# A change to a kernel

A Trainium2 kernel in raw Bass. Each change is traced through the code before it is run; then its result is given, and at the end why.

## The inputs

From the reference program:

~~~python
D_MODEL = 1024
BATCH = 1
SEQ = 512
DEPTH = 2
DEC_BATCH = 8
DEC_SEQ = 8
PAST_LEN = 1024
PAGE_SIZE = 128
N_A_LAYERS = DEPTH // 2
N_B_LAYERS = DEPTH - N_A_LAYERS
D_FF = 2816
CONV_WIDTH = 31
CONV_INNER = D_MODEL
GROUPS = ((128, 1), (512, 4), (2048, 16))
N_GROUPS = 3
HEADS_PER_GROUP = 8
HEAD_DIM = 64
ATTN_WIDTH = HEADS_PER_GROUP * HEAD_DIM
Q_WIDTH = N_GROUPS * ATTN_WIDTH
KV_WIDTH = N_GROUPS * 2 * ATTN_WIDTH
N_BUCKETS = 32
MAX_DISTANCE = 2048
QBLOCK = 128
EPS = 1e-6
NEG_INF = -1e30
kernel_name = "yoco_conformer_dilated_attn_step"
_drawn_inputs = setup_inputs
def setup_inputs(seed: int = 0) -> dict:
    key = jax.random.key(seed)
    ks = jax.random.split(key, 24)
    def nrm(k, shape, scale):
        return jax.random.normal(k, shape, jnp.float32) * scale
    def buf(w):
        return min(w, PAST_LEN)
    kvshape = (2, HEADS_PER_GROUP, HEAD_DIM)
    return {
        "x_prompt": nrm(ks[0], (BATCH, SEQ, D_MODEL), 1.0),
        "x_sample": nrm(ks[1], (DEC_BATCH, DEC_SEQ, D_MODEL), 1.0),
        "state_conv": nrm(ks[2], (N_A_LAYERS, DEC_BATCH, CONV_WIDTH - 1, CONV_INNER), 0.5),
        "cache_kv_w128": nrm(ks[3], (DEC_BATCH, buf(GROUPS[0][0])) + kvshape, 1.0),
        "cache_kv_w512": nrm(ks[4], (DEC_BATCH, buf(GROUPS[1][0])) + kvshape, 1.0),
        "cache_kv_w2048": nrm(ks[5], (DEC_BATCH, buf(GROUPS[2][0])) + kvshape, 1.0),
        "norms": 1.0 + nrm(ks[6], (DEPTH, 3, D_MODEL), 0.02),
        "ffn_w_in": nrm(ks[7], (DEPTH, 2, D_MODEL, 2 * D_FF), D_MODEL ** -0.5),
        "ffn_w_out": nrm(ks[8], (DEPTH, 2, D_FF, D_MODEL), D_FF ** -0.5),
        "conv_w_pw1": nrm(ks[9], (N_A_LAYERS, D_MODEL, 2 * CONV_INNER), D_MODEL ** -0.5),
        "conv_b_pw1": nrm(ks[10], (N_A_LAYERS, 2 * CONV_INNER), 0.02),
        "conv_w_dw": nrm(ks[11], (N_A_LAYERS, CONV_WIDTH, CONV_INNER), CONV_WIDTH ** -0.5),
        "conv_b_dw": nrm(ks[12], (N_A_LAYERS, CONV_INNER), 0.02),
        "conv_ln_g": 1.0 + nrm(ks[13], (N_A_LAYERS, CONV_INNER), 0.02),
        "conv_ln_b": nrm(ks[14], (N_A_LAYERS, CONV_INNER), 0.02),
        "conv_w_pw2": nrm(ks[15], (N_A_LAYERS, CONV_INNER, D_MODEL), CONV_INNER ** -0.5),
        "conv_b_pw2": nrm(ks[16], (N_A_LAYERS, D_MODEL), 0.02),
        "norm_kv": 1.0 + nrm(ks[17], (D_MODEL,), 0.02),
        "w_kv": nrm(ks[18], (D_MODEL, KV_WIDTH), D_MODEL ** -0.5),
        "attn_w_q": nrm(ks[19], (N_B_LAYERS, D_MODEL, Q_WIDTH), D_MODEL ** -0.5),
        "attn_w_o": nrm(ks[20], (N_B_LAYERS, ATTN_WIDTH, D_MODEL), ATTN_WIDTH ** -0.5),
        "rel_bias": nrm(ks[21], (N_BUCKETS, N_GROUPS * HEADS_PER_GROUP), 0.5),
        "norm_final": 1.0 + nrm(ks[22], (D_MODEL,), 0.02),
    }
def setup_inputs(seed=0):
    import zlib
    import numpy as np
    out = dict(_drawn_inputs(seed))
    spreads = {}
    factors = {'conv_ln_g': 4.029,
     'conv_ln_b': 4.637,
     'conv_b_pw2': 2.859,
     'norm_kv': 8.162,
     'norm_final': 8.045}
    for name, (base, spread) in spreads.items():
        noise = np.random.default_rng([zlib.crc32(name.encode()), seed]).standard_normal(out[name].shape)
        drawn = base * np.exp(spread * noise) if base else spread * noise
        out[name] = __import__('jax').numpy.asarray(drawn.astype(out[name].dtype))
    for name, factor in factors.items():
        out[name] = (out[name] * factor).astype(out[name].dtype)
    return out
~~~

## The kernel

This version passes the check below. Parts that the changes do not touch are left out, as marked.

~~~python
import concourse.bass as bass
from concourse import mybir
import numpy as np
f32, f32r = mybir.dt.float32, mybir.dt.float32r
ALU, ACT, AX = mybir.AluOpType, mybir.ActivationFunctionType, mybir.AxisListType
P = 128
D, FF, SEQ, NB, NT = 1024, 2816, 512, 8, 8
SMP = NB * NT
TOK = SEQ + SMP
HALF = TOK // 2
KD, KF = D // P, FF // P
CW = 31
# ... lines 13 to 15 left out
HEADS, HD, AW = 8, 64, 512
# ... lines 17 to 21 left out
TT = 5
# ... lines 23 to 30 left out
_W_PHASES = ("pw1", "pw2", "kv", "q", "wo")
CHUNKS = dict(pw1=16, pw2=8, kv=24, q=12, wo=4)
SIZE = {ph: 8 * P for ph in _W_PHASES}
MTILES = dict(pw1=16, pw2=0, kv=0, q=12, wo=0)
CB = {ph: sum(CHUNKS[x] for x in _W_PHASES[:n]) for n, ph in enumerate(_W_PHASES)}
MB = {ph: sum(MTILES[x] for x in _W_PHASES[:n]) for n, ph in enumerate(_W_PHASES)}
NEXT_SIZE = dict.fromkeys(_W_PHASES)
NEXT_SIZE["pw1"] = SIZE["pw2"]
# ... lines 39 to 46 stand in the diff
        if u + 1 < NU:
            order += [("A1", 1), ("A2", 1)] if u == 0 else [("A3", u + 1)]
# ... lines 49 to 55 stand in the diff
        order += [(x, u) for x in ("P1", "P2", "P4", "P6", "P7", "P5", "P3")]
    return {what: q + 1 for q, what in enumerate(order)}
def load_table():
    count, place = [0, 0, 0], {}
    for n in range(4):
        for t in range(SEGS * (NU + KD)):
            g, j = divmod(t, NU + KD)
            slot = (t + 2) % 3
# ... lines 64 to 74 stand in the diff
    return (SEGS * n + g) * NU + u + 1
def out_no(n, g, m):
    return (SEGS * n + g) * KD + m + 1
def term_no(n, p, x):
    base = 3 * (KD // 2) * n
    if n == 2:
        return base + (2 * p + x if x < 3 else KD + p + 1)
    return base + 3 * p + x
# ... lines 83 to 132 left out
def turn_table():
    order = [(("kp", 0, g), "act") for g in range(3)]
# ... lines 135 to 145 left out
    count, place = dict(act=0, dve=0), {}
    for q, (what, engine) in enumerate(order):
        count[engine] += 1
        place[what] = (q, engine, count[engine])
# ... lines 150 to 153 left out
        self.engine, self.sem, self.n, self.i, self.per = engine, sem, 0, None, 0
# ... lines 155 to 157 left out
    def wait(self, back=0):
        at = self.n - back
# ... lines 160 to 165 left out
def trunk_program(nc, I, O):
    sb0 = (nc.sbuf_usable_end - nc.sbuf_bytes_remaining + 63) // 64 * 64
    at = [sb0]
    def place(name, shape, dt=f32):
        t = nc.alloc_sbuf_tensor_at(name, shape, dt, offset=at[0])
        at[0] += (int(np.prod(shape[1:])) * 4 + 31) // 32 * 32
        return t
# ... lines 173 to 178 left out
    rstd = place("rstd", [P, 2, HALF])
    par = place("par", [P, KD, NPAR])
    ident = place("ident", [P, P])
    ones = place("ones", [P, P])
# ... lines 183 to 185 left out
    eps = place("eps", [P, 1])
    rstdT = place("rstdT", [P, 8])
    keep = at[0]
    at[0] = rstd_at
    hSa = place("hSa", [P, 4, P], f32r)
    at[0] = ta_at
    hSb = place("hSb", [P, 4, P], f32r)
    at[0] = keep
# ... lines 194 to 197 left out
        at[0] = A0
# ... lines 199 to 201 left out
    A_END = nc.sbuf_usable_end
    at[0] = w_at
    wst = place("wst", [P, 4, 8 * P])
    at[0] = w_at + 10 * BLK * 4
    wHL = place("wHL", [P, 2, 2, 8 * P], f32r)
    wH, wL = wHL[:, :, 0, :], wHL[:, :, 1, :]
    at[0] = w_at + 4 * BLK * 4
    hlA = place("hlA", [P, 3, 2, BLK], f32r)
    at[0] = w_at + 4 * BLK * 4
    oWA = place("oWA", [P, 2 * NU * P], f32r)
    RAW = 10
    at[0] = w_at + RAW * BLK * 4
# ... lines 214 to 217 left out
    at[0] = A0
    oWB = place("oWB", [P, 2 * NU * P], f32r)
    oW = (oWA, oWB)
    at[0] = A0 + 12 * BLK * 4
    tE = place("tE", [P, 3, KD // 2, 2, HALF], f32r)
# ... lines 223 to 228 stand in the diff
    def terms(skip, many, some):
        at[0] = C0_ + skip
        got = place(f"hM{many}{skip}", [P, many, 4, HALF]), place(f"hW{some}{skip}", [P, some, 4, HALF])
        assert at[0] <= A_END
        return got
    at[0] = C0_
# ... lines 235 to 243 left out
    at[0] = c_at
    cH, cL = place("cH", [P, KD, 2, HALF], f32r), place("cL", [P, KD, 2, HALF], f32r)
    at[0] = c_at
    uV, dW = place("uV", [P, 2, 4, VW]), place("dW", [P, 2, 4, NS, 32])
    assert at[0] <= c_at + 2 * KD * TOK * 4
    at[0] = A0
    cst = place("cst", [SMP, 2, D])
    at[0] = A0 + 2 * D * 4
    Rsb, sbias0 = place("Rsb", [24, R_LEN]), place("sbias0", [P, SC])
    at[0] = sb0 + KD * TOK * 4
# ... lines 254 to 257 left out
    at[0] = C0_
# ... lines 259 to 262 left out
    at[0] = C0_
# ... lines 264 to 268 left out
    at[0] = H0
# ... lines 270 to 281 left out
    at[0] = H0
    yg, yst = place("yg", [P, KD, 2, HALF]), place("yst", [P, 2, D])
    assert at[0] <= H0 + 2 * KD * TOK * 4
    ps = nc.alloc_psum_tensor("ps", [P, 8, 512], f32)
# ... lines 286 to 289 left out
    def tokens(t, k=None):
        return (t[:] if k is None else tile(t, k)).rearrange("p a b -> p (a b)")
# ... lines 292 to 302 left out
    kvs = nc.dram_tensor("kvs", (TOK, 6 * AW), f32, kind="Internal").ap()
    kvs3 = kvs.rearrange("t (g x) -> (t g) x", g=3)
    names = """par_in x_in0 x_in1 bias_in st_in rvec_out sbd_out sbias_in kv_out0 kv_out1 kv_copy cache_copy
# ... lines 306 to 312 stand in the diff
        b_in0 b_in1 t_mm t_act t_dve s_mm sm_ready p_ready dn_ready pn_ready pv_mm o_evac kc_in0 kc_in1 kc_in2
        vc_in0 vc_in1 yg_ready yt y_ready dve_self act_self pool_self""".split()
    S = {n: nc.alloc_semaphore(n) for n in names}
# ... lines 316 to 320 left out
    XV = dict(ffn0_in=0, ffn0=1, pw1=2, ffn1_in=3, ffn1=4, kv=5, ffn2_in=5, ffn2=6, q=7, ffn3_in=8, ffn3=9, final=10)
    SQ = dict(ffn0_in=1, pw1=2, ffn1_in=3, kv=4, ffn2_in=4, q=5, ffn3_in=6, final=7)
    GAIN = dict(ffn0_in=NORM, pw1=NORM + 1, ffn1_in=NORM + 2, kv=NORM_KV, ffn2_in=NORM + 3, q=NORM + 4,
                ffn3_in=NORM + 5, final=NORM_F)
# ... lines 325 to 330 stand in the diff
    def parts(what, n, g, u, x):
        r = slot_row(n, g, u)
        if what[0] == "A":
            a, b = {"A1": (0, 1), "A2": (1, 3), "A3": (0, 3)}[what]
# ... lines 335 to 362 left out
        if ph in ("pw2", "q"):
# ... lines 364 to 368 left out
    def _(sp):
        xp = I["x_prompt"][0].rearrange("(k p) n -> p k n", p=P)
        xs = I["x_sample"].rearrange("b t n -> (b t) n")
        def x_half(h):
            cols = slice(h * (D // 2), (h + 1) * (D // 2))
# ... lines 374 to 385 left out
        def chunk(ph, i, s, first=False):
# ... lines 387 to 425 left out
        def stream(ph, start=0):
# ... lines 427 to 591 left out
    def _(pool):
# ... lines 593 to 619 left out
        shift_cache(0, ph="pw1", start=1)
# ... lines 621 to 656 left out
        for n in range(6):
            pool.wait_ge(S["kv_evac"], 5 * n + 10)
            cols = slice(n * AW, (n + 1) * AW)
# ... lines 660 to 664 left out
        for g in range(3):
            keep = min(WIN[g], SEQ)
            cols = slice(2 * g * AW, 2 * (g + 1) * AW)
# ... lines 668 to 671 left out
        shift_cache(1, ph="ffn2", start=7, every=17)
# ... lines 673 to 683 left out
    def _(act):
        me = Steps(act, S["act_self"])
        def split_high(c, s, size):
# ... lines 687 to 693 left out
            nc.scalar.copy(wH[:, s % 2, 0:size], wst[:, s, 0:size]).then_inc(S["w_h"], 1)
        def gain_high(ph, k):
            act.wait_ge(S["x_ready"], KD * XV[ph] + k + 1)
            g = column(k, GAIN[ph])
            if ph == "final":
                nc.scalar.mul(tokens(yg, k), tokens(xT, k), g).then_inc(S["yg_ready"], 1)
            else:
                nc.scalar.mul(tokens(hH, k), tokens(xT, k), g).then_inc(S["h_h"], 1)
        def square(ph, k):
            n = SQ[ph] - 1
            act.wait_ge(S["x_ready"], KD * XV[ph] + k + 1)
            if k > 1:
# ... lines 706 to 714 stand in the diff
                                 ).then_inc(S["stdT_ready"], 1)
        def term_high(n, p, k):
            hM, hW = TERMS[n]
            m, w = p % hM.shape[1], p % hW.shape[1]
            ph = f"ffn{n}_in"
            act.wait_ge(S["x_ready"], KD * XV[ph] + 2 * p + k + 1)
            if k == 0 and p >= hW.shape[1]:
                act.wait_ge(S["t_ready"], term_no(n, p - hW.shape[1], 2))
            if k == 1 and p >= hM.shape[1]:
                act.wait_ge(S["t_ready"], term_no(n, p - hM.shape[1], 3))
            o = hW[:, w, 0:4:3] if k == 0 else hM[:, m, 0:3:2]
            nc.scalar.mul(o, xT[:, 2 * p + k], column(2 * p + k, GAIN[ph])).then_inc(S["t_x"], 1)
# ... lines 727 to 730 left out
        def unit_high(n, g, what, u):
            if u:
                users = {"A1": ("P1",), "A2": ("P2", "P4"), "A3": ("P1", "P2", "P4"), "SA": ("P6", "P7"),
                         "SB": ("P5", "P3")}[what]
                act.wait_ge(S["f_mm"], max(product_no(n, g, x, u - 1) for x in users))
            elif g:
                act.wait_ge(S["fo_mm"], out_no(n, 0, KD - 2 if what[0] == "A" else KD - 1))
            if what[0] == "A":
                slot, count = LOAD[n, g, u]
                act.wait_ge(S[f"f_in{slot}"], count)
            else:
                act.wait_ge(S["sums"], 3 * (unit_no(n, g, u) - 1) + (2 if what == "SA" else 3))
            o, a = parts(what, n, g, u, 0)
            nc.scalar.copy(o, a).then_inc(S["f_h"], 1)
        def out_high(n, g, m):
            if m >= KD:
                return
            if m == 0:
                act.wait_ge(S["f_mm"], product_no(n, g, "P4", NU - 1))
            elif m == 1:
                act.wait_ge(S["f_mm"], product_no(n, g, "P3", NU - 1))
            else:
                act.wait_ge(S["fo_mm"], out_no(n, g, m - 2))
            slot, count = LOAD[n, g, NU + m]
# ... lines 755 to 762 stand in the diff
                act.wait_ge(S["silu_in"], unit_no(n, g, u))
                nc.scalar.activation(ta[:], ta[:], ACT.Silu).then_inc(S["silu_done"], 1)
            def act_high(u):
                act.wait_ge(S["act_in"], unit_no(n, g, u))
                nc.scalar.copy(actH[:, u], tb[:]).then_inc(S["act_h"], 1)
            for u in range(NU):
# ... lines 769 to 783 stand in the diff
                        unit_high(n, g, "A3", u + 1)
                    else:
# ... lines 786 to 791 stand in the diff
        def outputs(n, g):
            for m in range(KD):
                out_high(n, g, m + 2)
                if g == 1:
                    if m >= KD - 2 and AFTER[n] != "final":
                        c = m - (KD - 2)
                        act.wait_ge(S["f_ready"], split_no(n, 1, "out", KD - 1))
# ... lines 799 to 817 left out
        def conv_out(n):
# ... lines 819 to 837 left out
        for n in range(3):
            a, b = n * 512, min(R_LEN, (n + 1) * 512)
            nc.scalar.mul(Rsb[:, a:b], ps[0:24, 4 + n, 0:b - a], -1.0).then_inc(S["b_ev"], 1)
# ... lines 841 to 848 left out
        for k in range(KD):
            act.wait_ge(S["ln_in"], k + 1)
            me.mark(nc.scalar.activation(cT[:, k], cT[:, k], ACT.Silu, scale=par[:, k:k + 1, LN_G],
                                         bias=par[:, k:k + 1, LN_B]))
            me.wait()
            nc.scalar.copy(cH[:, k], cT[:, k]).then_inc(S["h_h"], 1)
# ... lines 855 to 865 stand in the diff
            for x in ((1,), (2, 3))[k]:
                term_split_high(1, p, x)
            if m == 2:
# ... lines 869 to 874 stand in the diff
        for x in range(2):
            for src, c in ((hH, 0), (hL, SMP)):
                nx = nc.scalar.copy(hS[x][:, :, c:c + SMP], src[:, 4 * x:4 * x + 4, 1, HALF - SMP:HALF].bitcast(f32))
            nx.then_inc(S["hs_ready"], 1)
        for n in range(6):
            for s in range(4):
# ... lines 881 to 886 stand in the diff
                    if n >= 2:
                        act.wait_ge(S[f"kv_out{n % 2}"], 32 * (n // 2))
                    nc.scalar.mul(kvst[0:SMP, n % 2, 4, :], ps[SMP:P, 4, :], rstdT[SMP:P, 4:5]).then_inc(S["kv_low"], 1)
            if 1 <= n < 5:
                for k in range(2):
# ... lines 892 to 899 stand in the diff
        act.wait_ge(S["kv_out0"], 16 * 6)
        act.wait_ge(S["kv_out1"], 16 * 6)
        feed_forward(2)
        std("q")
# ... lines 904 to 944 left out
        for c in range(2):
            split_high(CB["wo"] + c, c, SIZE["wo"])
        act.wait_ge(S["t_dve"], TURN["o", NB - 1][2])
# ... lines 948 to 964 stand in the diff
    def _(dve):
        me = Steps(dve, S["dve_self"])
        def split_low(c, s, size):
            if size is None:
                return
            dve.wait_ge(S["w_h"], c + 1)
            nc.vector.tensor_tensor(wL[:, s % 2, 0:size], wst[:, s, 0:size], wH[:, s % 2, 0:size].bitcast(f32),
                                    ALU.subtract).then_inc(S["w_ready"], 1)
# ... lines 973 to 982 left out
        def invert_std(ph):
            dve.wait_ge(S["std_ready"], ROUND[ph])
            me.mark(nc.vector.reciprocal(rstd[:], rstd[:]))
            me.wait()
# ... lines 987 to 1013 left out
            nc.vector.tensor_tensor(o, a, h.bitcast(f32), ALU.subtract).then_inc(S["t_ready"], 1)
        def unit_low(n, g, what, u):
            dve.wait_ge(S["f_h"], split_no(n, g, what, u))
            o, a = parts(what, n, g, u, 1)
            h, _ = parts(what, n, g, u, 0)
            nc.vector.tensor_tensor(o, a, h.bitcast(f32), ALU.subtract).then_inc(S["f_ready"], 1)
# ... lines 1020 to 1025 left out
            nc.vector.tensor_tensor(o, a, h.bitcast(f32), ALU.subtract).then_inc(S["f_ready"], 1)
        def sums_1_3(n, g, u):
# ... lines 1028 to 1032 left out
            elif n:
                ph = ("", "pw2", "kv", "wo")[n]
                dve.wait_ge(S["w_ready"], CB[ph] + CHUNKS[ph] - 2)
# ... lines 1036 to 1039 left out
        def sum_2(n, g, u):
            dve.wait_ge(S["sums"], 3 * (unit_no(n, g, u) - 1) + 1)
            nc.vector.tensor_tensor(blk[:, 0], blk[:, slot_row(n, g, u)], blk[:, 2], ALU.subtract
                                    ).then_inc(S["sums"], 1)
        def sum_4(n, g, u):
            dve.wait_ge(S["sums"], 3 * (unit_no(n, g, u) - 1) + 2)
            nc.vector.tensor_tensor(blk[:, 3], blk[:, slot_row(n, g, u) + 2], blk[:, 0], ALU.subtract
                                    ).then_inc(S["sums"], 1)
        def units_sums(n, g):
# ... lines 1049 to 1056 stand in the diff
            def sums_of_first(u):
                no = unit_no(n, g, u)
                dve.wait_ge(S["f_mm"], max(product_no(n, g, "P2", u), product_no(n, g, "P6", u)))
                dve.wait_ge(S["p1_copied"], no)
                nc.vector.tensor_tensor(cs[:, 1:3], ps[:, B["P6"]:B["P2"] + 1, 0:HALF],
                                        cs[:, 0:1].broadcast_to([P, 2, HALF]), ALU.add).then_inc(S["c11_out"], 1)
            def sums_of_second(u):
                no = unit_no(n, g, u)
                dve.wait_ge(S["f_mm"], max(product_no(n, g, "P7", u), product_no(n, g, "P5", u)))
                dve.wait_ge(S["c11_out"], no)
                nc.vector.tensor_tensor(cs[:, 4:6], ps[:, B["P7"]:B["P5"] + 1, 0:HALF],
                                        cs[:, 1:2].broadcast_to([P, 2, HALF]), ALU.add).then_inc(S["u34_out"], 1)
            def up_sums(u):
                dve.wait_ge(S["f_mm"], product_no(n, g, "P4", u))
                dve.wait_ge(S["u34_out"], unit_no(n, g, u))
                nc.vector.tensor_tensor(tb[:, ::-1], ps[:, B["P5"]:B["P4"] + 1, 0:HALF],
                                        cs[:, 4:5].broadcast_to([P, 2, HALF]), ALU.add).then_inc(S["c22_out"], 1)
            def gate_sum(u):
                no = unit_no(n, g, u)
                dve.wait_ge(S["f_mm"], product_no(n, g, "P3", u))
# ... lines 1077 to 1083 stand in the diff
                dve.wait_ge(S["silu_done"], unit_no(n, g, u))
                nc.vector.tensor_tensor(tb[:], ta[:], tb[:], ALU.mult).then_inc(S["act_in"], 1)
            def act_low(u):
                dve.wait_ge(S["act_h"], unit_no(n, g, u))
                nc.vector.tensor_tensor(actL[:, u], tb[:], actH[:, u].bitcast(f32), ALU.subtract
                                        ).then_inc(S["act_ready"], 1)
            for u in range(NU):
# ... lines 1091 to 1099 stand in the diff
                    sums_1_3(n, g, u + 1)
                    sum_2(n, g, u + 1)
# ... lines 1102 to 1115 stand in the diff
                    else:
                        out_low(n, g, 0)
                    sums_of_first(u)
                    if more:
                        unit_low(n, g, "SA", u + 1)
# ... lines 1121 to 1126 stand in the diff
        def outputs(n, g):
            for m in range(KD):
                if g == 0 and m == KD - 3:
                    units_sums(n, 1)
# ... lines 1131 to 1134 left out
                if m >= 2:
                    dve.wait_ge(S["x_ready"], KD * XV[f"ffn{n}" if g == 0 else AFTER[n]] + m - 1)
# ... lines 1137 to 1142 left out
                nc.vector.tensor_tensor(xT[:, m], xT[:, m], px[m % 2], ALU.add).then_inc(S["x_ready"], 1)
# ... lines 1144 to 1162 left out
            nc.vector.tensor_copy(o[:, SEQ:TOK], ps[:, 2 * p + 1, 0:SMP]).then_inc(S["x_ready"], 1)
# ... lines 1164 to 1245 left out
        for k in range(KD):
            nc.vector.tensor_tensor(cT[:, k], cT[:, k], rstd[:], ALU.mult).then_inc(S["ln_in"], 1)
            if k:
                low_of("pw2", cL, cT, cH, k - 1)
        low_of("pw2", cL, cT, cH, KD - 1)
        for m in range(KD):
# ... lines 1252 to 1265 stand in the diff
                c = 4 * n + s + 2
                if n == 0 and s == 2:
# ... lines 1268 to 1273 stand in the diff
                    dve.wait_ge(S["pe_chunk"], CB["kv"] + 4 * n + 4)
                    for t in range(4):
                        nc.vector.tensor_scalar(kvst[:, n % 2, t, :], ps[:, t, :], rstdT[:, t:t + 1], None, ALU.mult
                                                ).then_inc(S["kv_evac"], 1)
                    dve.wait_ge(S["kv_low"], n + 1)
                    nc.vector.scalar_tensor_tensor(kvst[0:SMP, n % 2, 4, :], ps[0:SMP, 4, :], rstdT[0:SMP, 4:5],
                                                   kvst[0:SMP, n % 2, 4, :], ALU.mult, ALU.add).then_inc(S["kv_evac"], 1)
                split_low(CB["kv"] + c, c % 4, SIZE["kv"] if c < 24 else NEXT_SIZE["kv"])
            if 1 <= n < 5:
                for k in range(2):
                    term_sums(2, n - 1, k)
                for x in (1, 2):
# ... lines 1286 to 1292 stand in the diff
        invert_std("q")
        me.mark(nc.vector.tensor_scalar(rstd[:], rstd[:], -HD ** -0.5, None, ALU.mult))
        me.wait()
        for c in range(12):
            split_low(CB["q"] + c + 2, (c + 2) % 4, SIZE["q"] if c < 10 else None)
            dve.wait_ge(S["pe_chunk"], CB["q"] + c + 1)
# ... lines 1299 to 1363 left out
        for s in range(-1, UNITS + 3):
# ... lines 1365 to 1375 left out
            if 0 <= s - 1 < UNITS:
                dve.wait_ge(S["p_ready"], s)
                n = 2 if prompt_unit(s - 1) else 1
                nc.vector.reciprocal(inv[:, s - 1, 0:n], den[:, s - 1, 0:n]).then_inc(S["dn_ready"], 1)
# ... lines 1380 to 1382 left out
        for c in range(2):
            split_low(CB["wo"] + c, c, SIZE["wo"])
        dve.wait_ge(S["o_evac"], UNITS)
# ... lines 1386 to 1404 stand in the diff
        me.wait()
        for t in range(TT):
            r = P if t < 4 else SMP
# ... lines 1408 to 1410 left out
            nc.vector.tensor_scalar(yst[0:r, t % 2, :], ps[0:r, 2 * (t % 2):2 * (t % 2) + 2, :].rearrange(
                "p a b -> p (a b)"), rstdT[0:r, t:t + 1], None, ALU.mult).then_inc(S["y_ready"], 1)
    @block.tensor
    def _(pe):
# ... lines 1415 to 1421 left out
            return [ps[:, 2 * p + t, 0:HALF] for t in range(2)]
        def square_sum(bank=2):
# ... lines 1424 to 1436 stand in the diff
                if first:
                    pe.wait_ge(S["px_ready"], out_no(2, 1, KD - 2))
                for s in range(4):
                    pe.wait_ge(S["w_ready"], i * 4 + (cb + s + 1))
                    pe.wait_ge(S["evac"], i * 4 + (mb + s + 1))
                    if first and s == 3:
                        pe.wait_ge(S["std_ready"], ROUND[ph])
# ... lines 1444 to 1449 left out
                    if first and s == 0:
                        pe.wait_ge(S["sq_ready"], SQ[ph])
                        square_sum().then_inc(S["ss_done"], 1)
            body(0, True)
            with pe.Fori(1, n) as i:
                body(i, False)
        WEIGHTS = {**{x: (hlA[:, q, 0], hlA[:, q, 1]) for q, x in enumerate(("P1", "P4", "P2"))},
# ... lines 1457 to 1494 stand in the diff
                product("P4")
                pe.wait_ge(S["px_ready"], out_no(n, 0, KD - 1))
                product("P2")
                ready("SB", 0)
# ... lines 1499 to 1502 left out
            def cycle(i, u):
                before = unit_no(n, g, u) - 1
                def at(count, per):
                    return i * 2 * per + count
                pe.wait_ge(S["f_ready"], at(split_no(n, g, "A1" if u == 1 else "A3", u), 3))
# ... lines 1508 to 1513 stand in the diff
                pe.wait_ge(S["c22_out"], at(before, 1))
                product("P4")
                pe.wait_ge(S["f_ready"], at(split_no(n, g, "SA", u), 3))
                product("P6")
                product("P7")
                pe.wait_ge(S["f_ready"], at(split_no(n, g, "SB", u), 3))
                product("P5")
                pe.wait_ge(S["c12_out"], at(before, 1))
# ... lines 1522 to 1527 left out
        def outputs(n, g):
            pe.wait_ge(S["u34_out"], unit_no(n, g, NU - 1))
            def body(i, first):
                for m in range(2):
# ... lines 1532 to 1534 left out
                    for k in range(NU):
                        if first and m == 0 and k in (0, NU - 1):
                            pe.wait_ge(S["act_ready"], unit_no(n, g, NU - 2 if k == 0 else NU - 1))
                        cols, lows = slice(k * P, (k + 1) * P), slice((NU + k) * P, (NU + k + 1) * P)
# ... lines 1539 to 1684 left out
        def kv_columns(n, first):
            for s in range(4):
# ... lines 1687 to 1689 left out
                for t in range(TT):
                    if s == 0 and not first:
                        pe.wait_ge(S["kv_evac"], n * 5 + (t + 1))
                    if t == 4 and first and s % 2 == 0:
                        pe.wait_ge(S["hs_ready"], s // 2 + 1)
# ... lines 1695 to 1704 left out
                            nc.tensor.matmul(ps[:, t, :], both, a, start=k == 0, stop=False)
                            nx = nc.tensor.matmul(ps[:, t, :], both, b, start=False, stop=k == KD - 1)
# ... lines 1707 to 1713 stand in the diff
        feed_forward(2)
        in_phase("q")
        def bank_for(what):
            q = TURN[what][0]
            if q >= 3:
                _, engine, n = TURN[TURNS[q - 3]]
                pe.wait_ge(S[f"t_{engine}"], n)
# ... lines 1721 to 1728 left out
        def keys_sample(e, x, j):
            if j == 0:
                pe.wait_ge(S[f"kc_in{x}"], (16, 64, 32)[x] * (e + 1))
            out, cols = bank_for(("ks", e, x, j)), slice(j * P, (j + 1) * P)
# ... lines 1733 to 1788 left out
        def values(i):
# ... lines 1790 to 1803 left out
            else:
                e = sample_unit(i)
                pe.wait_ge(S[f"vc_in{e % 2}"], 112 * (e // 2 + 1))
                for k in range(10):
                    n = P if k < 9 else 24
                    for j in range(PAIRS):
                        cols = slice(j * P, (j + 1) * P)
# ... lines 1811 to 1840 left out
        for m in range(KD):
            s = m // 2
            pe.wait_ge(S["w_ready"], CB["wo"] + s + 1)
            if m >= 2:
                pe.wait_ge(S["x_ready"], KD * XV["ffn3_in"] + m - 1)
            for k in range(PAIRS):
                if m == 0:
                    pe.wait_ge(S["h_ready"], HB["wo"] + k + 1)
                cols = slice(k * 2 * P + m % 2 * P, k * 2 * P + m % 2 * P + P)
                nx = split_mm(halves(m % 2), wH[:, s % 2, cols], wL[:, s % 2, cols], oH[:, k], oL[:, k], k == 0,
                              k == PAIRS - 1)
# ... lines 1852 to 1858 stand in the diff
        for t in range(TT):
            r = P if t < 4 else SMP
# ... lines 1861 to 1884 left out
~~~

## The check

Each version is built for the chip and then run in the instruction-level simulator with its race detector on. The run must end, and the outputs must be finite and agree with the reference within bounds. A version can fail by a data race, a semaphore race, a deadlock, NaN or inf, wrong values, a read of memory that it has not written, or a refusal by the build. The simulator fills memory that was never written with NaN and refuses most reads of bytes that still belong to an earlier tile.

## Change 1, to the kernel above

~~~diff
--- before.py
+++ after.py
@@ -39,8 +39,9 @@
 BLK = 4 * P
 SEGS, NU = 2, KF // 2
 FFN = {f"ffn{n}": n for n in range(4)}
-def split_table():
-    order = [("A1", 0), ("A2", 0), ("SA", 0), ("SB", 0)]
+KINDS = (("SA", "SB", "A1", "A2"), ("A1", "A2", "SA", "SB"))
+def split_table(g):
+    order = [(what, 0) for what in KINDS[g]]
     for u in range(NU):
         if u:
             order.append(("SB", u))
@@ -49,7 +50,7 @@
             order.append(("SA", u + 1))
     order += [("out", m) for m in range(KD)]
     return {what: q + 1 for q, what in enumerate(order)}
-FIRST = (("P1", "P5", "P6", "P2", "P7", "P4", "P3"), ("P1", "P4", "P2", "P5", "P6", "P7", "P3"))
+FIRST = (("P1", "P6", "P5", "P2", "P7", "P4", "P3"), ("P1", "P4", "P2", "P5", "P6", "P7", "P3"))
 def product_table(g):
     order = [(x, 0) for x in FIRST[g]]
     for u in range(1, NU):
@@ -64,11 +65,11 @@
             count[slot] += 64 if j < NU else 16
             place[n, g, j] = (slot, count[slot])
     return place
-SPLIT, PRODUCT, LOAD = split_table(), [product_table(g) for g in range(SEGS)], load_table()
+SPLIT, PRODUCT, LOAD = [split_table(g) for g in range(SEGS)], [product_table(g) for g in range(SEGS)], load_table()
 def a_split(u, what):
     return "A3" if u > 1 else what
 def split_no(n, g, what, u):
-    return (SEGS * n + g) * len(SPLIT) + SPLIT[what, u]
+    return (SEGS * n + g) * len(SPLIT[g]) + SPLIT[g][what, u]
 def product_no(n, g, what, u):
     return (SEGS * n + g) * len(PRODUCT[g]) + PRODUCT[g][what, u]
 def unit_no(n, g, u):
@@ -223,6 +224,9 @@
     C0_ = at[0]
     actH, actL = place("actH", [P, NU, 2, HALF], f32r), place("actL", [P, NU, 2, HALF], f32r)
     assert at[0] <= A_END
+    at[0] = C0_ + (2 * NU - 2) * TOK * 4
+    diag = place("diag", [P, TT, P])
+    assert at[0] <= A_END
     at[0] = sb0 + KD * TOK * 4
     tM = place("tM", [P, 4, KD // 2, 2, HALF], f32r)
     assert at[0] <= w_at
@@ -306,7 +310,7 @@
         state_copy conv_out y_out0 y_out1 w_h w_ready pe_chunk wo_even evac x_ready h_h h_ready
         f_in0 f_in1 f_in2 sums f_h f_ready f_mm fo_mm t_x t_sum t_h t_ready p1_copied c11_out u34_out c22_out
         c12_out silu_in px_ready
-        sq_in sq_added sq_ready ss_done std_ready ssT_done stdT_ready silu_done act_in act_h act_ready kv_low hs_ready ident_ready
+        sq_in sq_added sq_ready ss_done std_ready ssT_done stdT_ready silu_done act_in act_h act_ready kv_low hs_ready root_done inv_done diag_ready bc_mm bc_out ident_ready
         consts_ready par_t par_ready x_t b_mm b_ev sel_ready glu_done st_t st_ready u_ready u_t u_ev
         c_ready mu_mm cc_ready csq_ready var_mm lnstd_ready ln_in kv_evac wr_ready wq_in taps_ready uv_in0 uv_in1
         conv_mm cp_ready un_ready q_ready k_in v_in0 v_in1
@@ -325,6 +329,8 @@
     AFTER = ("pw1", "kv", "q", "final")
     ROUND = dict(ffn0_in=1, pw1=2, ffn1_in=3, ffn2_in=4, q=5, ffn3_in=6)
     ROUNDT = dict(kv=1, final=2)
+    SUMS = dict(ffn0=1, pw1=2, ffn1=3, q=4, ffn3=5)
+    ROOT = {0: 1, 1: 2, 3: 3}
     P_BANK = dict(P7=0, P5=1, P4=2, P3=3, P1=5, P6=6, P2=7)
     def slot_row(n, g, j):
         return RAW + 4 * LOAD[n, g, j][0]
@@ -706,9 +712,26 @@
                 act.wait_ge(S["sq_added"], (KD - 2) * n + k - 1)
             nc.scalar.activation(ta[:] if k else tb[:], xT[:, k], ACT.Square).then_inc(S["sq_in"], 1)
         def std(ph):
-            act.wait_ge(S["ss_done"], ROUND[ph])
+            act.wait_ge(S["ss_done"], SUMS[ph])
             nc.scalar.activation(rstd[:], pair(1), ACT.Sqrt, scale=1.0 / D, bias=eps[:, 0:1]
                                  ).then_inc(S["std_ready"], 1)
+        def roots(n):
+            act.wait_ge(S["ss_done"], SUMS[f"ffn{n}"])
+            nc.scalar.activation(rstdT[:, 0:TT], ps[:, 4, 0:TT], ACT.Sqrt, scale=1.0 / D, bias=eps[:, 0:1]
+                                 ).then_inc(S["root_done"], 1)
+        def scales(n):
+            if n in ROOT:
+                act.wait_ge(S["inv_done"], ROOT[n])
+            act.wait_ge(S["t_ready"], term_no(n, KD // 2 - 1, 3))
+            for t in range(4):
+                nc.scalar.mul(diag[:, t], ident[:], rstdT[:, t:t + 1])
+            nc.scalar.mul(diag[0:SMP, 4, 0:SMP], ident[0:SMP, 0:SMP], rstdT[0:SMP, 4:5]).then_inc(S["diag_ready"], 1)
+        def scales_out(n, sample):
+            act.wait_ge(S["bc_mm"], 2 * n + sample + 1)
+            if sample:
+                nc.scalar.copy(tokens(rstd)[:, SEQ:TOK], ps[:, 4, 0:SMP]).then_inc(S["std_ready"], 1)
+            else:
+                nc.scalar.copy(tokens(rstd)[:, 0:SEQ], ps[:, 4, :]).then_inc(S["bc_out"], 1)
         def std_tokens(ph):
             act.wait_ge(S["ssT_done"], ROUNDT[ph])
             nc.scalar.activation(rstdT[:, 0:TT], ps[:, 6, 0:TT], ACT.Sqrt, scale=1.0 / D, bias=eps[:, 0:1]
@@ -755,8 +778,8 @@
             act.wait_ge(S[f"f_in{slot}"], count)
             o, a = out_parts(n, g, m, 0)
             nc.scalar.copy(o, a).then_inc(S["f_h"], 1)
-        def units_start(n, g, kinds=("A1", "A2", "SA", "SB")):
-            for what in kinds:
+        def units_start(n, g, kinds=None):
+            for what in kinds or KINDS[g]:
                 unit_high(n, g, what, 0)
         def units(n, g):
             def silu(u):
@@ -769,15 +792,19 @@
                 if u:
                     unit_high(n, g, "SB", u)
                     silu(u - 1)
+                elif g == 0:
+                    if n in ROOT:
+                        roots(n)
+                    scales(n)
                 act.wait_ge(S["f_mm"], product_no(n, g, "P1", u))
                 if u:
                     act.wait_ge(S["c11_out"], unit_no(n, g, u - 1))
                 nc.scalar.copy(cs[:, 0], ps[:, P_BANK["P1"], 0:HALF]).then_inc(S["p1_copied"], 1)
                 if u == 0:
                     unit_high(n, g, "A1", 1)
+                    unit_high(n, g, "A2", 1)
                     if g == 0:
-                        std(f"ffn{n}_in")
-                    unit_high(n, g, "A2", 1)
+                        scales_out(n, 0)
                 else:
                     act_high(u - 1)
                     if u + 1 < NU:
@@ -786,6 +813,8 @@
                         out_high(n, g, 0)
                 if u + 1 < NU:
                     unit_high(n, g, "SA", u + 1)
+                if u == 0 and g == 0:
+                    scales_out(n, 1)
             silu(NU - 1)
             out_high(n, g, 1)
             act_high(NU - 1)
@@ -855,11 +884,6 @@
         for m in range(KD):
             c = CB["pw2"] + m + 2
             split_high(c, c % 4, SIZE["pw2"] if m < KD - 2 else NEXT_SIZE["pw2"])
-            if m == KD - 1:
-                act.wait_ge(S["conv_out"], 16 * 9)
-                act.wait_ge(S["rvec_out"], 16)
-                act.wait_ge(S["sbd_out"], 16)
-                units_start(1, 0)
             p, k = divmod(m, 2)
             term_high(1, p, k)
             square("ffn1_in", m)
@@ -869,6 +893,14 @@
                 act.wait_ge(S["b_mm"], 2)
                 for n, (a, b) in enumerate(((C1, C2), (C2, C0), (C0, SC))):
                     nc.scalar.mul(sbias0[:, a:b], ps[:, (7, 4, 5)[n], 0:b - a], -1.0).then_inc(S["b_ev"], 1)
+            if m == KD - 3:
+                act.wait_ge(S["conv_out"], 16 * 9)
+                act.wait_ge(S["rvec_out"], 16)
+                act.wait_ge(S["sbd_out"], 16)
+                units_start(1, 0, ("SA", "SB"))
+            if m == KD - 2:
+                act.wait_ge(S["w_ready"], CB["pw2"] + CHUNKS["pw2"])
+                units_start(1, 0, ("A1", "A2"))
         feed_forward(1)
         act.wait_ge(S["h_ready"], HB["kv"] + KD)
         act.wait_ge(S["sq_ready"], SQ["kv"])
@@ -881,6 +913,9 @@
                 if n == 0 and s == 2:
                     std_tokens("kv")
                 split_high(CB["kv"] + 4 * n + 2 + s, (s + 2) % 4, SIZE["kv"] if n < 5 or s < 2 else NEXT_SIZE["kv"])
+                if n == 5 and s == 2:
+                    act.wait_ge(S["w_ready"], CB["kv"] + CHUNKS["kv"])
+                    units_start(2, 0)
                 if s == 3:
                     act.wait_ge(S["pe_chunk"], CB["kv"] + 4 * n + 4)
                     act.wait_ge(S["kv_evac"], 5 * n + 5)
@@ -892,8 +927,6 @@
                     term_high(2, n - 1, k)
                 for x in (1, 2):
                     term_split_high(2, n - 1, x)
-        act.wait_ge(S["w_ready"], CB["kv"] + CHUNKS["kv"])
-        units_start(2, 0)
         act.wait_ge(S["pe_chunk"], CB["kv"] + CHUNKS["kv"])
         for p in range(KD // 2):
             term_split_high(2, p, 3)
@@ -948,17 +981,19 @@
         act.wait_ge(S["o_evac"], UNITS)
         for k in range(PAIRS):
             nc.scalar.copy(oH[:, k], oT[:, k]).then_inc(S["h_h"], 1)
+        units_start(3, 0, ("SA", "SB"))
         for m in range(KD):
             if m % 2 == 0:
                 c = m // 2 + 2
                 split_high(CB["wo"] + c, c % 4, SIZE["wo"] if c < 4 else NEXT_SIZE["wo"])
-            if m == KD - 2:
-                units_start(3, 0)
             p, k = divmod(m, 2)
             term_high(3, p, k)
             square("ffn3_in", m)
             for x in ((1,), (2, 3))[k]:
                 term_split_high(3, p, x)
+            if m == 4:
+                act.wait_ge(S["w_ready"], CB["wo"] + CHUNKS["wo"])
+                units_start(3, 0, ("A1", "A2"))
         feed_forward(3)
         std_tokens("final")
     @block.vector
@@ -1049,8 +1084,8 @@
             sums_1_3(n, g, 0)
             sum_2(n, g, 0)
             sum_4(n, g, 0)
-        def units_start(n, g, kinds=("A1", "A2", "SA", "SB")):
-            for what in kinds:
+        def units_start(n, g, kinds=None):
+            for what in kinds or KINDS[g]:
                 unit_low(n, g, what, 0)
         def units(n, g):
             B = P_BANK
@@ -1077,7 +1112,10 @@
                 dve.wait_ge(S["u34_out"], no)
                 nc.vector.tensor_tensor(cs[:, 3], ps[:, B["P3"], 0:HALF], cs[:, 5], ALU.add
                                         ).then_inc(S["c12_out"], 1)
-                dve.wait_ge(S["c12_out"], no)
+            def gate_scale(u):
+                dve.wait_ge(S["c12_out"], unit_no(n, g, u))
+                if u == 0 and g == 0:
+                    dve.wait_ge(S["std_ready"], ROUND[f"ffn{n}_in"])
                 nc.vector.tensor_tensor(ta[:], cs[:, 2:4], rstd[:], ALU.mult).then_inc(S["silu_in"], 1)
             def gated(u):
                 dve.wait_ge(S["c22_out"], unit_no(n, g, u))
@@ -1091,9 +1129,17 @@
                 more = u + 1 < NU
                 if u:
                     gate_sum(u - 1)
-                    unit_low(n, g, "SB", u)
-                if u:
+                    if u == 1 and g == 0:
+                        unit_low(n, g, "SB", u)
+                        gate_scale(u - 1)
+                    else:
+                        gate_scale(u - 1)
+                        unit_low(n, g, "SB", u)
                     gated(u - 1)
+                elif g == 0:
+                    if n in ROOT:
+                        dve.wait_ge(S["root_done"], ROOT[n])
+                        nc.vector.reciprocal(rstdT[:, 0:TT], rstdT[:, 0:TT]).then_inc(S["inv_done"], 1)
                 else:
                     unit_low(n, g, "A1", 1)
                 if more:
@@ -1102,14 +1148,19 @@
                     sum_4(n, g, u + 1)
                 if u:
                     act_low(u - 1)
-                if u == 0:
+                if u == 0 and g == 0:
+                    unit_low(n, g, "A1", 1)
+                    sums_of_first(u)
+                    unit_low(n, g, "A2", 1)
+                    sums_of_second(u)
+                    up_sums(u)
+                    unit_low(n, g, "SA", 1)
+                elif u == 0:
                     sums_of_first(u)
                     sums_of_second(u)
                     unit_low(n, g, "A2", 1)
                     unit_low(n, g, "SA", 1)
                     up_sums(u)
-                    if g == 0:
-                        invert_std(f"ffn{n}_in")
                 else:
                     if more:
                         unit_low(n, g, "A3", u + 1)
@@ -1121,6 +1172,7 @@
                     sums_of_second(u)
                     up_sums(u)
             gate_sum(NU - 1)
+            gate_scale(NU - 1)
             out_low(n, g, 1)
             gated(NU - 1)
             act_low(NU - 1)
@@ -1252,14 +1304,16 @@
             c = CB["pw2"] + m
             residual("pw2", m, c, m % 2, None)
             split_low(c + 2, (m + 2) % 4, SIZE["pw2"] if m < KD - 2 else NEXT_SIZE["pw2"])
-            if m == KD - 3:
-                units_sums(1, 0)
             p, k = divmod(m, 2)
-            if m == KD - 1:
-                units_start(1, 0)
             term_sums(1, p, k)
             for x in ((1,), (2, 3))[k]:
                 term_split_low(1, p, x)
+            if m == KD - 4:
+                units_sums(1, 0)
+            elif m == KD - 3:
+                units_start(1, 0, ("SA", "SB"))
+            elif m == KD - 2:
+                units_start(1, 0, ("A1", "A2"))
         feed_forward(1)
         for n in range(6):
             for s in range(4):
@@ -1268,6 +1322,8 @@
                     dve.wait_ge(S["stdT_ready"], 1)
                     nc.vector.reciprocal(rstdT[:, 0:TT], rstdT[:, 0:TT]).then_inc(S["kv_evac"], 5)
                     dve.wait_ge(S["kv_evac"], 5)
+                if n == 5 and s == 2:
+                    units_start(2, 0)
                 if s == 3:
                     if n >= 2:
                         dve.wait_ge(S[f"kv_out{n % 2}"], 32 * (n // 2))
@@ -1286,7 +1342,6 @@
                     term_split_low(2, n - 1, x)
             if n == 4:
                 units_sums(2, 0)
-        units_start(2, 0)
         for p in range(KD // 2):
             term_split_low(2, p, 3)
         feed_forward(2)
@@ -1386,19 +1441,19 @@
         dve.wait_ge(S["t_dve"], TURN["o", NB - 1][2])
         for k in range(PAIRS):
             low_of("wo", oL, oT, oH, k)
+        units_sums(3, 0)
+        units_start(3, 0, ("SA", "SB"))
         for m in range(KD):
             residual("wo", m, CB["wo"] + m // 2, m % 2, 1.0)
             if m % 2 == 1:
                 c = m // 2 + 2
                 split_low(CB["wo"] + c, c % 4, SIZE["wo"] if c < 4 else NEXT_SIZE["wo"])
-            if m == KD - 3:
-                units_sums(3, 0)
-            if m == KD - 2:
-                units_start(3, 0)
             p, k = divmod(m, 2)
             term_sums(3, p, k)
             for x in ((1,), (2, 3))[k]:
                 term_split_low(3, p, x)
+            if m == 4:
+                units_start(3, 0, ("A1", "A2"))
         feed_forward(3)
         dve.wait_ge(S["stdT_ready"], 2)
         me.mark(nc.vector.reciprocal(rstdT[:, 0:TT], rstdT[:, 0:TT]))
@@ -1424,13 +1479,12 @@
             for t in range(2):
                 nx = nc.tensor.matmul(ps[:, bank + t, 0:HALF], ones[:], tb[:, t, :], start=True, stop=True)
             return nx
-        def square_sum_tokens():
+        def square_sum_tokens(bank=6):
             t_ = tokens(tb)
             for t in range(TT):
                 r = P if t < 4 else SMP
-                nc.tensor.matmul(ps[0:r, 6, t:t + 1], t_[:, t * P:t * P + r], ones[:, 0:1], start=True, stop=True)
-            nc.tensor.matmul(ps[SMP:P, 6, 4:TT], t_[:, SEQ:TOK], ones[:, 0:1], start=True, stop=True
-                             ).then_inc(S["ssT_done"], 1)
+                nc.tensor.matmul(ps[0:r, bank, t:t + 1], t_[:, t * P:t * P + r], ones[:, 0:1], start=True, stop=True)
+            return nc.tensor.matmul(ps[SMP:P, bank, 4:TT], t_[:, SEQ:TOK], ones[:, 0:1], start=True, stop=True)
         def in_phase(ph):
             n, cb, mb = CHUNKS[ph] // 4, CB[ph], MB[ph]
             def body(i, first):
@@ -1457,38 +1511,62 @@
                    **{x: (hlS[:, q, 0], hlS[:, q, 1]) for q, x in enumerate(("P6", "P7", "P5", "P3"))}}
         TERM = {"P1": tE[:, 0], "P5": tE[:, 1], "P6": tE[:, 2], "P2": tM[:, 0], "P7": tM[:, 1], "P3": tM[:, 2],
                 "P4": tM[:, 3]}
-        def product(what, terms=None):
+        def quarter(what, p):
             out = ps[:, P_BANK[what], 0:HALF]
             wh, wl = WEIGHTS[what]
+            cols = slice(p * P, (p + 1) * P)
+            nc.tensor.matmul(out, wh[:, cols], TERM[what][:, p, 0], start=p == 0, stop=False)
+            nc.tensor.matmul(out, wh[:, cols], TERM[what][:, p, 1], start=False, stop=False)
+            nx = nc.tensor.matmul(out, wl[:, cols], TERM[what][:, p, 0], start=False, stop=p == KD // 2 - 1)
+            if p == KD // 2 - 1:
+                nx.then_inc(S["f_mm"], 1)
+        def product(what):
             for p in range(KD // 2):
-                if terms is not None:
-                    pe.wait_ge(S["t_ready"], term_no(terms, p, {"P1": 1, "P5": 1, "P6": 2}.get(what, 3)))
-                cols = slice(p * P, (p + 1) * P)
-                nc.tensor.matmul(out, wh[:, cols], TERM[what][:, p, 0], start=p == 0, stop=False)
-                nc.tensor.matmul(out, wh[:, cols], TERM[what][:, p, 1], start=False, stop=False)
-                nx = nc.tensor.matmul(out, wl[:, cols], TERM[what][:, p, 0], start=False, stop=p == KD // 2 - 1)
-            nx.then_inc(S["f_mm"], 1)
+                quarter(what, p)
+        def first_unit(n):
+            x = KD * XV[f"ffn{n}_in"]
+            def part(what, p):
+                if p == 0:
+                    pe.wait_ge(S["f_ready"], split_no(n, 0, {"P1": "A1", "P2": "A2", "P4": "A2", "P6": "SA", "P7": "SA",
+                                                             "P5": "SB", "P3": "SB"}[what], 0))
+                pe.wait_ge(S["t_ready"], term_no(n, p, {"P1": 1, "P5": 1, "P6": 2}.get(what, 3)))
+                quarter(what, p)
+            if n == 2:
+                for what in ("P1", "P6", "P5"):
+                    if what == "P5":
+                        pe.wait_ge(S["kv_evac"], 32)
+                    for p in range(4):
+                        part(what, p)
+                pe.wait_ge(S["kv_evac"], 35)
+                for p in range(4):
+                    for what in ("P2", "P7", "P4", "P3"):
+                        part(what, p)
+            else:
+                for p in range(3):
+                    for what in ("P1", "P6", "P2"):
+                        part(what, p)
+                    if p == 0:
+                        pe.wait_ge(S["x_ready"], x + KD - 1)
+                    for what in ("P7", "P5"):
+                        part(what, p)
+                pe.wait_ge(S["sq_ready"], SQ[f"ffn{n}_in"])
+                square_sum_tokens(4).then_inc(S["ss_done"], 1)
+                pe.wait_ge(S["x_ready"], x + KD)
+                for p in range(3):
+                    for what in ("P4", "P3"):
+                        part(what, p)
+                for what in FIRST[0]:
+                    part(what, 3)
+            pe.wait_ge(S["diag_ready"], n + 1)
+            nc.tensor.matmul(ps[:, 4, :], ones[:], diag[:, 0:4].rearrange("p a b -> p (a b)"), start=True, stop=True
+                             ).then_inc(S["bc_mm"], 1)
         def units(n, g):
             def ready(what, u):
                 pe.wait_ge(S["f_ready"], split_no(n, g, what, u))
-            ph = f"ffn{n}_in"
-            ready("A1", 0)
             if g == 0:
-                product("P1", n)
-                pe.wait_ge(S["x_ready"], KD * XV[ph] + KD)
-                if n == 2:
-                    pe.wait_ge(S["kv_evac"], 35)
-                ready("SB", 0)
-                product("P5", n)
-                product("P6", n)
-                product("P2", n)
-                pe.wait_ge(S["sq_ready"], SQ[ph])
-                square_sum().then_inc(S["ss_done"], 1)
-                product("P7", n)
-                pe.wait_ge(S["std_ready"], ROUND[ph])
-                product("P4", n)
-                product("P3", n)
-            else:
+                first_unit(n)
+            else:
+                ready("A1", 0)
                 pe.wait_ge(S["px_ready"], out_no(n, 0, KD - 2))
                 product("P1")
                 ready("A2", 0)
@@ -1508,6 +1586,10 @@
                 pe.wait_ge(S["p1_copied"], at(before, 1))
                 product("P1")
                 if u == 1:
+                    if g == 0:
+                        pe.wait_ge(S["bc_out"], n + 1)
+                        nc.tensor.matmul(ps[:, 4, 0:SMP], ones[0:SMP, :], diag[0:SMP, 4, 0:SMP], start=True, stop=True
+                                         ).then_inc(S["bc_mm"], 1)
                     ready("A2", 1)
                 pe.wait_ge(S["c11_out"], at(before, 1))
                 product("P2")
@@ -1707,7 +1789,7 @@
                 nx.then_inc(S["pe_chunk"], 1)
                 if first and s == 1:
                     pe.wait_ge(S["sq_ready"], SQ["kv"])
-                    square_sum_tokens()
+                    square_sum_tokens().then_inc(S["ssT_done"], 1)
         kv_columns(0, True)
         with pe.Fori(1, 6) as n:
             kv_columns(n, False)
@@ -1852,7 +1934,7 @@
             nx.then_inc(S["wo_even" if m % 2 == 0 else "pe_chunk"], 1)
         feed_forward(3)
         pe.wait_ge(S["sq_ready"], SQ["final"])
-        square_sum_tokens()
+        square_sum_tokens().then_inc(S["ssT_done"], 1)
         pe.wait_ge(S["yg_ready"], KD)
         pe.wait_ge(S["x_ready"], KD * (XV["final"] + 1))
         ygf = yg[:].rearrange("p k a b -> p k (a b)")
~~~

### Trace

1. Hunks in order.
 - `split_table(g)`, `KINDS`: segment 0 starts SA, SB, A1, A2; `SPLIT` is per g.
 - `FIRST[0]`: P6 and P5 swap.
 - New SBUF `diag` inside actL; five new semaphores; `SUMS`, `ROOT`.
 - ACT: `std` counts by `SUMS`; new `roots`, `scales`, `scales_out` use rstdT, diag, rstd and bank 4; unit starts move in pw2, kv and wo.
 - DVE: `gate_scale` leaves `gate_sum`; the reciprocal now acts on rstdT; sums and starts move.
 - PE: `quarter`, `first_unit`, two broadcast matmuls, and `square_sum_tokens(bank)`.

2. Is `diag` in bounds and dead there? actH and actL are each 11·576·4 = 25344 B. `diag` starts at 20·2304 = 46080, the start of actL[9], and takes 2560 B, ending at 48640, within 50688. actL[9] is written by `act_low(9)`, long after `scales_out(n, 1)` has waited for `bc_mm`. hM and hW may lie under diag, so `act.wait_ge(S["t_ready"], term_no(n, KD // 2 - 1, 3))` must cover every term. For n≠2 it is base+9+3 = base+12; for n=2, base+8+3+1 = base+12. Both are the full twelve.

3. Does split order agree on all queues for g=0? Table: SA0=1, SB0=2, A1_0=3, A2_0=4, then A1_1=5, A2_1=6, SA_1=7, SB_1=8. ACT at u=0 issues A1, A2, SA for unit 1, then SB at u=1. DVE issues A1 1, A2 1 and SA 1, then SB 1. Middle trips keep their A3, SA, SB order. For n=1, ACT has SA, SB at m=5 and A1, A2 at m=6, as DVE does; n=3 has SA, SB before the loop and A1, A2 at m=4 on both. The n=0 calls are left out. A wait in the left-out SP code that took `SB` of unit 0 to cover A1 and A2 would now be weak; no printed line shows one.

4. Products: does f_mm follow `FIRST[0]`? For n≠2 all p=3 quarters run over `FIRST[0]`, and only p=3 increments. For n=2, P1, P6, P5 finish in turn, then p=3 gives P2, P7, P4, P3. The sequence is the same. Interleaved groups sit in different banks, so the Trainium skill's warning about two groups clearing one zero region does not apply; each group has its own start at p=0.

5. Banks. P1, P6, P2 use 5, 6, 7. P7 and P5 use 0 and 1, after x_ready x+7, when residual m=6 (pair 0) has been read. P4 and P3 use 2 and 3, after x+8. For n=2, kv uses banks 0 to 4; kv_evac is 5 from the reciprocal and 25 for n=0..4, so 31 and 32 are t=0 and t=1 of n=5. P5 on bank 1 waits 32, the rest 35. ACT's read of bank 4 ends before `kv_low`, which DVE awaits before count 35. Bank 6 held the kv token sums, read by ACT at n=0, well before SA's split. Each change of owner is covered.

6. Bank 4 within an FFN: PE writes sums and increments ss_done; ACT reads in `roots`; DVE inverts rstdT after root_done; ACT waits inv_done and makes diag; PE waits diag_ready before overwriting bank 4. The second broadcast waits bc_out. bc_mm values are 2n+1 and 2n+2, matching `2 * n + sample + 1`. Intermediate diag writes have no increment, but the skill's PSUM page gives ScalarE a strict FIFO, and the last write carries the increment.

7. Is the mathematics equal? ones.T @ diag gives each column its token's 1/std on all 128 partitions, and `tokens(rstd)` flattens the same 576 columns. The sample part uses K=64 rows with 64 columns. rstdT column 4 has both halves filled by the two 64-row matmuls. For n=2 rstdT is already inverted by DVE for kv, of the same x (`SQ` 4 for both); ACT awaited kv_evac before. Every operand is fp32; matmul width 512 is one bank.

8. Counts. ss_done goes ffn0, pw1, ffn1, q, ffn3 = 1..5, as `SUMS`. std_ready still gains one per ROUND, for the four ffn rounds through the sample copy. `ROOT` 1, 2, 3 matches root_done and inv_done. ssT_done moved to the callers, with 1 and 2 kept.

9. Can u=0 deadlock? DVE first waits root_done, which needs ss_done, which PE reaches after `sq_ready` and three quarters, none needing unit 1. DVE then does sums of unit 1, and A1 1 waits for ACT, which needs f_mm of P1 and inv_done, already given. `scales_out(n, 0)` needs diag and P3 only. `scales_out(n, 1)` needs P1 of unit 1, whose A1 and p1_copied are earlier. At u=1 DVE does `unit_low(SB 1)` before `gate_scale(0)`; ACT issues SB 1 before `silu(0)`. No cycle forms.

10. rstd: `gate_scale(0)` waits std_ready; the prompt copy is earlier on ACT and ordered through bc_out. hSa shares rstd's bytes, but its kv readers precede the broadcast on PE. tb is rewritten by `up_sums`, after P4, which follows the square sum on PE.

11. Early starts in pw2. At DVE m=4 chunk 6 has been split, so w_ready is CB+7 and the internal wait of CB+6 holds; sums write rows 0 to 3, wst slots 0 and 1, whose chunks 4 and 5 are done. hlA is rows 4 to 9 and overlaps wst slots 2 and 3; ACT at m=6 waits w_ready CB+8, given by DVE at m=5. The staging bytes at A0 are covered by the conv_out, rvec_out and sbd_out waits, kept before SA.

12. kv: at n=5, s=2, ACT waits CB+24, given by DVE at s=1 (c=23). hlA stops at row 10, where wHL starts, so PE's last chunk is not hit. hlS is now written while PE may still read kv operands; hlS's placement is left out. oWB at A0 waits on P3 before its write, which suggests hlS lies there, apart from tM; hH/hL cannot be placed exactly from the printed lines.

13. wo: DVE splits chunks 0 and 1 before `units_sums(3, 0)`, so CB+2 is there; A1 waits CB+4, given at m=3. The load of n=3 unit 0 goes to slot (0+2)%3 = 2, rows 18 to 21, beyond wHL's rows 10 to 17. Whether SP issues it without a later wo wait is in left-out lines. oT is read by `low_of` before the sums, so SA cannot overtake that read.

14. ident and ones: both are persistent; `ident` was used by PE before x_ready can reach ACT, so `scales(0)` reads a written tile through that chain, as far as printed lines show.

15. Forecast: nothing printed breaks. The riskiest new access is diag over the term buffers and actL, closed by the wait on `term_no(n, KD // 2 - 1, 3)`. The remaining exposure is a race or deadlock through unseen SP waits or the placement of hlS. A pass is the likelier result.

Verdict before the run: it passes the check (chance of passing: 77 in 100).

### Result

The version passed the check. It also gave the right result on a Trainium2 chip.

## Why change 1 passed

A near version failed with a data race:

~~~text
PsumBankConflict: PSUM bank conflict (core 0): DVE READ(ps) and the earlier PE WRITE(ps) both use PSUM bank 7, partitions 0-31, and nothing orders them: the earlier instruction is PE instruction #139 and engine DVE is only synchronized with PE instructions through #129.
Prior Instruction I-9039 :  PE Matmult wait:S[p1_copied]>=1 out=[dt.float32@ps_set+4032:[[4096, 128], [1, 64]]] in=[dt.float32@diag_75_set+512:[[640, 64], [1, 64]], dt.float32@ones_56_set:[[128, 64], [1, 128]]] start_tensor_calc=True stop_tensor_calc=True tile_size=(64, 128) tile_position=(0, 0) 
[cut]
~~~

From that version to this one (the hunks that bear on the fault; 3 others are left out):

~~~diff
--- before.py
+++ after.py
@@ -727,8 +727,10 @@
                 nc.scalar.mul(diag[:, t], ident[:], rstdT[:, t:t + 1])
             nc.scalar.mul(diag[0:SMP, 4, 0:SMP], ident[0:SMP, 0:SMP], rstdT[0:SMP, 4:5]).then_inc(S["diag_ready"], 1)
-        def scales_out(n):
-            act.wait_ge(S["bc_mm"], n + 1)
-            nc.scalar.copy(tokens(rstd)[:, 0:SEQ], ps[:, 4, 0:SEQ])
-            nc.scalar.copy(tokens(rstd)[:, SEQ:TOK], ps[:, 7, SEQ - SMP:SEQ]).then_inc(S["std_ready"], 1)
+        def scales_out(n, sample):
+            act.wait_ge(S["bc_mm"], 2 * n + sample + 1)
+            if sample:
+                nc.scalar.copy(tokens(rstd)[:, SEQ:TOK], ps[:, 4, 0:SMP]).then_inc(S["std_ready"], 1)
+            else:
+                nc.scalar.copy(tokens(rstd)[:, 0:SEQ], ps[:, 4, :]).then_inc(S["bc_out"], 1)
         def std_tokens(ph):
             act.wait_ge(S["ssT_done"], ROUNDT[ph])
@@ -1555,6 +1559,4 @@
                     part(what, 3)
             pe.wait_ge(S["diag_ready"], n + 1)
-            pe.wait_ge(S["p1_copied"], unit_no(n, 0, 0))
-            nc.tensor.matmul(ps[:, 7, SEQ - SMP:SEQ], ones[0:SMP, :], diag[0:SMP, 4, 0:SMP], start=True, stop=True)
             nc.tensor.matmul(ps[:, 4, :], ones[:], diag[:, 0:4].rearrange("p a b -> p (a b)"), start=True, stop=True
                              ).then_inc(S["bc_mm"], 1)
@@ -1585,7 +1587,9 @@
                 product("P1")
                 if u == 1:
+                    if g == 0:
+                        pe.wait_ge(S["bc_out"], n + 1)
+                        nc.tensor.matmul(ps[:, 4, 0:SMP], ones[0:SMP, :], diag[0:SMP, 4, 0:SMP], start=True, stop=True
+                                         ).then_inc(S["bc_mm"], 1)
                     ready("A2", 1)
-                    if g == 0:
-                        pe.wait_ge(S["std_ready"], ROUND[f"ffn{n}_in"])
                 pe.wait_ge(S["c11_out"], at(before, 1))
                 product("P2")
~~~

The near version broke where the 64 sample columns of 1/std are broadcast.

The near version put them in bank 7, at `ps[:, 7, SEQ - SMP:SEQ]`. The message's offset 4032 is 7·512 + 448, and its `diag` offset 512 is 4·128. Bank 7 is also P2's bank. The DVE read is likely `sums_of_first(0)`, which reads `ps[:, B["P6"]:B["P2"] + 1, 0:HALF]` after waiting only for P2/P6 and `p1_copied`. The PE matmul waited for `p1_copied` too, so nothing ordered the two. Their columns, 0 to 287 and 448 to 511, are disjoint, yet the Trainium skill's PSUM page says engines collide per bank and quadrant, whatever the address.

Here the sample matmul writes `ps[:, 4, 0:SMP]`. No product in `P_BANK` uses bank 4, and the printed DVE reads of a unit leave it alone. `pe.wait_ge(S["bc_out"], n + 1)` holds PE until ACT has copied the prompt columns out. `act.wait_ge(S["bc_mm"], 2 * n + sample + 1)` holds each ACT copy until its own matmul. Bank 7 is next written by P2 of unit 1, behind the `c11_out` wait that follows the DVE read. The deciding rule comes from the message and the skill page.

The trace in hindsight. The forecast was right. Steps 5 and 6 decided it: step 5 followed the owners of the banks, and step 6 followed bank 4 through ss_done, root_done, inv_done, diag_ready, bc_out and bc_mm, and the numbers recount. The last step ranked `diag` as riskiest, while the near run points to the bank of the sample broadcast; step 6 had closed that with `bc_out`. Step 6 leans on the strict FIFO of ScalarE for the earlier `diag` writes, which states queue order. Steps 3, 12 and 13 left SP's waits and the place of hlS open, with a guess in step 12 that hlS lies at A0. The pass settles those doubts for the simulator; the right chip result found no harm there.

To carry over. When a small matmul result is parked in unused columns of a PSUM bank, list every other engine's access to that whole bank and find the wait that orders it; disjoint columns give no protection.
